# A change to a kernel

A Trainium2 kernel in raw Bass. Each change is traced through the code before it is run; then its result is given, and at the end why.

## The inputs

From the reference program:

~~~python
D_MODEL = 1024
BATCH = 1
SEQ = 1024
DEPTH = 1
HEAD_DIM = 64
D_ATTN = D_MODEL // 2
N_HEADS = D_ATTN // HEAD_DIM
DILATED_GROUPS = ((128, 1), (512, 4), (2048, 16))
N_GROUPS = len(DILATED_GROUPS)
N_QKV = 3 * N_GROUPS * N_HEADS * HEAD_DIM
D_HYENA = D_MODEL // 2
HYENA_ORDER = 2
FILTER_EMB = 33
FILTER_WIDTH = 64
DECAY_TARGET = 1e-2
FAST_DECAY_PCT = 0.3
SLOW_DECAY_PCT = 1.5
N_IN = N_QKV + D_ATTN + 3 * D_HYENA + D_HYENA + 2 * D_MODEL
DEEPNORM_ALPHA = (2 * DEPTH) ** 0.25
DEEPNORM_BETA = (8 * DEPTH) ** -0.25
LN_EPS = 1e-5
D_MIX = D_MODEL
SSM_WIDTH = D_MIX // 2
SSM_GROUP = 16
SSM_GROUPS = SSM_WIDTH // SSM_GROUP
SSM_STATE = 64
MLA_HEADS = 4
QK_NOPE = 128
QK_ROPE = 64
QK_DIM = QK_NOPE + QK_ROPE
V_HEAD = 128
MLA_WIDTH = MLA_HEADS * V_HEAD
Q_LORA = 256
KV_LORA = 128
PLE_DIM = 256
ROPE_THETA = 10000.0
Q_BLOCK = 128
RMS_EPS = 1e-6
DT_MIN = 1e-3
DT_MAX = 1e-1
MAX_POS_OFFSET = 4096
DEEPNORM_ALPHA_2 = (2 * DEPTH) ** 0.25
D_IN = sum(IN_SPLITS)
def setup_inputs(seed=0):
    out = dict(first_inputs(seed))
    for name, value in second_inputs(seed + 1).items():
        if name != "x":
            out[name + "_2"] = value
    return out
def setup_inputs(seed=0):
    import zlib
    import numpy as np
    out = dict(_drawn_inputs(seed))
    spreads = {}
    factors = {'b_ada': 4.304,
     'b_in': 5.459,
     'conv_b': 4.704,
     'filt_bias': 3.695,
     'b_out': 8.0,
     'ln_b': 5.656,
     'ln_emb_b_2': 2.901,
     'a_re_2': 64.0,
     'a_im_2': 64.0,
     'log_dt_2': 64.0,
     'b_re_2': 64.0,
     'b_im_2': 64.0,
     'c_re_2': 64.0,
     'c_im_2': 64.0,
     'w_glu_2': 7.655,
     'b_glu_2': 64.0,
     'q_norm_g_2': 8.0,
     'kv_norm_g_2': 8.0,
     'ln_b_2': 2.841}
    for name, (base, spread) in spreads.items():
        noise = np.random.default_rng([zlib.crc32(name.encode()), seed]).standard_normal(out[name].shape)
        drawn = base * np.exp(spread * noise) if base else spread * noise
        out[name] = __import__('jax').numpy.asarray(drawn.astype(out[name].dtype))
    for name, factor in factors.items():
        out[name] = (out[name] * factor).astype(out[name].dtype)
    return out
~~~

## The kernel

This version passes the check below. Parts that the changes do not touch are left out, as marked.

~~~python
import math
from contextlib import ExitStack
from dataclasses import dataclass
from typing import Callable
import numpy as np
import concourse.bass as bass
from concourse import mybir
fp32 = mybir.dt.float32
fp32r = mybir.dt.float32r
i32 = mybir.dt.int32
ALU = mybir.AluOpType
ACT = mybir.ActivationFunctionType
AX = mybir.AxisListType
P = 128
# ... lines 15 to 17 left out
KT = D // P
NT = S // P
HD = 64
CH = 512
N_QKV = 4608
COL_GATTN = N_QKV
COL_HY = COL_GATTN + CH
COL_R = COL_HY + 4 * CH
# ... lines 26 to 52 left out
def shape_constants():
# ... lines 54 to 63 left out
    out["deltas"] = np.abs(np.linspace(math.log(1e-2) / 1.5, math.log(1e-2) / 0.3, CH, dtype=f32))
# ... lines 65 to 94 left out
        self.PS = self.ctx.enter_context(nc.psum_tensor("banks", [P, 8, 512], fp32))
# ... lines 96 to 104 left out
    def at(self, off, *dims):
        assert off + int(np.prod(dims)) <= ARENA, (off, dims)
        return self.shaped(self.A[:, off:off + int(np.prod(dims))], dims)
# ... lines 108 to 174 left out
def front(K):
    nc, io, PS = K.nc, K.io, K.PS
    flat = lambda banks: banks.rearrange("p a b -> p (a b)")
    tile = lambda slot, i, n=1: K.at(SLOT[slot] + CH * i, n * CH)
    def two(a, b):
        (sa, i), (sb, j) = a, b
        first, step = SLOT[sa] + CH * i, SLOT[sb] + CH * j - SLOT[sa] - CH * i
        assert step >= CH and first + 2 * step <= ARENA
        return K.A[:, first:first + 2 * step].rearrange("p (t c) -> p t c", t=2)[:, :, 0:CH]
    both = lambda slot, i: K.at(SLOT[slot] + CH * i, 2, CH)
# ... lines 185 to 191 left out
    late = K.at(SLOT[5] + 4 * CH, 2, 2, CH)
    gate_row, gate_bias, cond = K.at(SLOT[5] + 7 * CH, 256), K.at(SLOT[5] + 6 * CH, 256), K.at(SLOT[5] + 6 * CH + 256, KT, 32)
    o = HT_HI
    mod = K.at(o, CH); o += CH
    w4_first, bias_first = K.at(SLOT[5], CH), K.at(SLOT[5] + CH, CH)
# ... lines 197 to 202 left out
    w4_late, delta, bias_late, tcol = K.at(o, CH), K.at(o + CH, CH), K.at(o + 2 * CH, CH), K.at(o + 3 * CH, 16)
    w4, bias_rows, h3 = [w4_late, w4_first], [bias_late, bias_first], gate
    z_rows, x1_rows = K.at(SLOT[6], NT, CH), K.at(SLOT[5], NT, CH)
# ... lines 206 to 209 left out
    K.h_parts = [(K.part(f"h{c}_hi", HT_HI + 2 * S * c, 2, S), K.part(f"h{c}_rest", HT + 2 * S * c, 2, S)) for c in range(KT // 2)]
# ... lines 211 to 213 left out
    spilled = nc.dram_tensor("filter_spectra", (2, P, 8 * CH), fp32, kind="Internal").ap()
# ... lines 215 to 220 left out
    def spectrum(order, l):
        if order == 0:
            return K.at(SLOT[1] + 2 * CH * l, 2, CH)
        return K.at(SLOT[2] + 2 * CH * l if l < 4 else SLOT[5] + 2 * CH * (l - 4), 2, CH)
# ... lines 225 to 228 left out
    def inverse_tiles(l):
        slot, i = ((4, 4), (4, 6), (4, 0), (4, 2), (3, 0), (3, 2), (3, 4), (3, 6))[l]
        return K.at(SLOT[slot] + CH * i, 2, CH)
# ... lines 232 to 236 left out
    with ExitStack() as ctx:
# ... lines 238 to 255 left out
        def _(sp):
# ... lines 257 to 286 left out
            def load_filter(a):
                for d in range(2):
                    c0 = a * 1024 + d * CH
                    sp.dma_start(w4[a][HD * d:HD * d + HD, :], io["filt_w4"][0, :, c0:c0 + CH]).then_inc(filt_in, 16)
# ... lines 291 to 313 left out
            sp.dma_start(K.at(SLOT[2], 8 * CH), spilled[0]).then_inc(h1_in, 16)
# ... lines 315 to 317 left out
            sp.dma_start(K.at(SLOT[5], 8 * CH), spilled[1]).then_inc(h1_in, 16)
# ... lines 319 to 333 left out
        def _(pool):
# ... lines 335 to 352 left out
            for n in range(2):
                pool.wait_ge(hs_ready, 4 * (n + 1))
                pool.dma_start(spilled[n], K.at(SLOT[1 + n], 8 * CH)).then_inc(spill_out, 16)
# ... lines 356 to 358 left out
        def _(pe):
# ... lines 360 to 397 left out
            def modulation(pair):
                for i in (2 * pair, 2 * pair + 1):
                    pe.wait_ge(wada_in[i], 16)
                if pair:
                    pe.wait_ge(mod_taken, pair)
                for k in range(KT):
                    for q in range(4):
                        last = nc.tensor.matmul(PS[32 * q:32 * q + 32, 2, 0:256], cond[:, k, :], wada[2 * pair + q // 2][:, k, q % 2 * 256:q % 2 * 256 + 256],
# ... lines 406 to 532 left out
        def _(act):
# ... lines 534 to 548 left out
            def modulation_rows(pair):
                act.wait_ge(mod_done, pair + 1)
                dst = mod[:, pair * 256:(pair + 1) * 256] if pair < 2 else gate_row
                nc.scalar.copy(dst, PS[:, 2, 0:256]).then_inc(mod_taken, 1)
# ... lines 553 to 558 left out
            def take_columns(n):
                act.wait_ge(tr_done, n + 1)
                nc.scalar.copy(hT[:, n % 8, n // 8 * 512:(n // 8 + 1) * 512], PS[:, 4 + n % 3, :]).then_inc(xt_taken, 1)
# ... lines 562 to 568 left out
            def round_h(n):
                h, c = n // 4, n % 4
                half = slice(h * 512, (h + 1) * 512)
# ... lines 572 to 575 left out
                nc.scalar.copy(K.h_parts[c][0][:, :, half], hT[:, 2 * c:2 * c + 2, half]).then_inc(h_hi, 1)
            def take_spectrum(stage, l):
# ... lines 578 to 582 left out
                nc.scalar.copy(K.at(SLOT[1] + 2 * CH * l, 2 * CH), flat(PS[:, 4 + 2 * (l % 2):6 + 2 * (l % 2), :])).then_inc(hs_ready, 1)
            def round_weights(T):
                act.wait_ge(w_in[T % 2], 16 * (T // 2 + 1))
                nc.scalar.copy(w_parts[T % 2][0], w_slots[:, T % 2, :]).then_inc(w_hi, 1)
            def take_rows(T):
# ... lines 588 to 591 left out
                for h in range(2):
                    last = nc.scalar.copy(dst[:, 4 * h:4 * h + 4, c * P:(c + 1) * P], PS[:, 2 * (T % 2) + h, :].rearrange("p (i c) -> p i c", c=P))
                last.then_inc(row_ready, 1)
            def take_projection(T):
# ... lines 596 to 608 left out
                for h in range(2):
                    act.wait_ge(proj_mm, 2 * T + h + 1)
                    half = slice(h * 512, (h + 1) * 512)
                    src = PS[:, 2 * (T % 2) + h, :]
                    if T < GHY:
                        dst = ub if T < X2 else x2[:, T - X2, :]
                        last = nc.scalar.activation(dst[:, half], src, ACT.Identity, bias=hyc[:, T:T + 1], scale=cols1[:, 84 + T:85 + T])
                    elif T < 16:
                        last = nc.scalar.activation(ghy[T - GHY][:, half], src, ACT.Silu, bias=bias)
                    else:
                        t, dst = T - 16, pair_dest[T - 16][:, half]
# ... lines 620 to 625 left out
            def take_inverse(a, l):
# ... lines 627 to 630 left out
                if a == 0:
                    nc.scalar.copy(dst, src).then_inc(iv_ready, 1)
                else:
                    for c in range(2):
                        last = nc.scalar.copy(dst.rearrange("p a (c b) -> p c a b", b=P)[:, 2 * c:2 * c + 2],
# ... lines 636 to 642 left out
            for n, name in enumerate(("filt_b1", "filt_b2", "filt_b3", "filt_freq")):
# ... lines 644 to 703 left out
        def _(dve):
# ... lines 705 to 834 left out
            def rest_of_h(n):
                h, c = n // 4, n % 4
                hi, lo = K.h_parts[c]
                half = slice(h * 512, (h + 1) * 512)
                dve.wait_ge(h_hi, n + 1)
                nc.vector.tensor_tensor(lo[:, :, half], hT[:, 2 * c:2 * c + 2, half], hi[:, :, half].bitcast(fp32), ALU.subtract).then_inc(h_rest, 1)
# ... lines 841 to 865 left out
            b_hy, taps = cols1[:, COL_HY // P:COL_HY // P + 12], [cols1[:, 72 + 12 * j:84 + 12 * j] for j in range(3)]
            axpy(edge[:, :, 0], taps[0], -1.0, b_hy, ALU.mult)
            axpy(edge[:, :, 1], taps[2], -1.0, b_hy, ALU.mult)
            link(nc.vector.tensor_tensor(hyc, taps[1], b_hy, ALU.mult))
# ... lines 870 to 944 left out
            for c in range(4):
                blocks = lambda v: v.rearrange("p (a b) -> p a b", b=P)
                yc = K.at(SLOT[6], 8, CH)[:, :, c * P:(c + 1) * P]
# ... lines 948 to 969 left out
VECS = 1408 + 64
STEPS = VECS + 7 * D
def dilated_attention(K):
    nc, io, PS = K.nc, K.io, K.PS
# ... lines 974 to 1044 left out
    with ExitStack() as ctx:
# ... lines 1046 to 1058 left out
        def _(sp):
# ... lines 1060 to 1086 left out
            for n, v in enumerate((io["b_out"][0], io["ln_g"][0], io["ln_b"][0], io["ln_emb_g_2"], io["ln_emb_b_2"])):
# ... lines 1088 to 1120 left out
        def _(pe):
# ... lines 1122 to 1134 left out
            def value_rows(j, n):
# ... lines 1136 to 1139 left out
                for i, v in enumerate(V_JOBS[n]):
# ... lines 1141 to 1143 left out
            def scores(j, u):
# ... lines 1145 to 1151 left out
                for g in ((1, 2) if strided else (0,)):
                    for h, head in enumerate(heads):
# ... lines 1154 to 1170 left out
            def values(j, u):
# ... lines 1172 to 1179 left out
                for b, v in enumerate(blocks):
# ... lines 1181 to 1241 left out
        def _(act):
            def round_weights(T):
                act.wait_ge(w_in[T % 2], 16 * ((T - TILES - 1) // 2 + 1))
                nc.scalar.copy(w_parts[T % 2][0], w_slots[:, T % 2, :]).then_inc(w_hi, 1)
            def round_branch_weights(m):
# ... lines 1247 to 1249 left out
                nc.scalar.copy(wy_parts[m % 2][0], wy_slots[:, m % 2, :]).then_inc(w_hi, 1)
# ... lines 1251 to 1276 left out
            def take_output(j, q):
                act.wait_ge(pv_done, UNITS * j + 4 * q + 4)
                nc.scalar.copy(oT[:, 1 - q // 2, q % 2 * 512:(q % 2 + 1) * 512], PS[:, 4 + q % 2, :]).then_inc(o_ready, 1)
            round_weights(TILES + 1)
            act.wait_ge(K.yhy_out, 16)
            for j in range(pairs):
# ... lines 1283 to 1301 left out
                if j == 0:
                    act.wait_ge(sel_in, 32)
                    nc.scalar.copy(sel[0:36, :, :], sel_raw[0:36, :, :]).then_inc(sel_ready, 1)
                    act.wait_ge(sel_ready, 1)
                nc.scalar.copy(wrow[0:36, :], flat(PS[0:36, 4:6, :])).then_inc(wrow_hi, 1)
                for n in more[18:20]:
                    take_projection(n)
            def round_branch(raw, parts, c):
                nc.scalar.copy(parts[c][0], raw[c]).then_inc(y_hi, 1)
# ... lines 1311 to 1357 left out
        def _(dve):
# ... lines 1359 to 1452 left out
            for m in range(32):
                k, half = m % 16 // 2, slice(m % 2 * 512, (m % 2 + 1) * 512)
# ... lines 1455 to 1458 left out
                out = merged[:, k, half]
# ... lines 1460 to 1462 left out
                else:
                    gate = gates[k][:, half]
# ... lines 1465 to 1484 left out
            self.statistics(row, h)
        self.link(nc.vector.bn_aggr(st[:, 12:14], st[:, 0:12]))
        self.link(nc.vector.tensor_scalar(st[:, 14:15], st[:, 13:14], 1e-5, None, ALU.add), self.var)
        self.dve.wait_ge(self.std, self.var.n)
        self.link(nc.vector.reciprocal(st[:, 15:16], st[:, 15:16]))
        self.link(nc.vector.scalar_tensor_tensor(row, row, st[:, 12:13], gamma, ALU.subtract, ALU.mult))
        self.link(nc.vector.scalar_tensor_tensor(row, row, st[:, 15:16], beta, ALU.mult, ALU.add), *([final] if final else []))
TC = 8
NCH = S // TC
S5M, QTAP, S5S = VECS, VECS + 4096, 10688
S5T, S5W, S5TMP, S5U, S5X, S5G, S5B = 28032, 32128, 36224, 38272, 42368, 46464, 50560
EARLY = 28544
def output_and_states(K):
    nc, io, PS = K.nc, K.io, K.PS
    vec = K.at(VECS, 5, D)
    xin = K.at(VECS + 5 * D, 2, D)
    work = K.at(VECS + 7 * D, 2, D)
    stat = K.at(S5T, 16)
    gate, merged, ident, cols2 = K.at(GATE, D), K.at(MERGED, KT, S), K.at(IDENT, P), K.at(COLS2, 64)
    wout = K.at(WOUT, KT, D)
    x2r, x2T = K.at(X2R, NT, D), K.at(X2T, KT, S)
    x_class = io["x"][0].rearrange("(n r) d -> n r d", r=8)
    xs = K.at(S5X, 32, TC, 16)
    yg = K.at(S5T, TC, CH)
    QR, QN = K.at(QTAP, 16, 9, 16), K.at(QTAP + 2304, 16, 9, 16)
    Tc, Ts = K.at(S5T, 16, NCH), K.at(S5T + 2048, 16, NCH)
# ... lines 1511 to 1517 stand in the diff
    kB, C = K.at(S5B, 2, 16, 16), K.at(S5B + 512, 2, 16, 16)
    pw, rev = K.at(S5B + 1024, 2, 9, 16), K.at(S5B + 1312, 2, 8, 16)
    braw, dskip = K.at(S5B + 1568, 2, 16, 16), K.at(S5B + 2080, CH)
    o = S5S
    ldt = K.at(STEPS, 32)
    names = ("dt", "arg", "magarg", "kk", "mag", "rho", "den", "nr", "kre", "kim", "ta", "tb", "abre", "abim", "arg2")
    v = {}
    for n in names:
        v[n] = K.at(o, 16); o += 16
    args = K.at(o, 4, 16); o += 64
    trig = K.at(o, 4, 16); o += 64
    assert o <= X2T
    are, aim = cols2[:, 0:16], cols2[:, 16:32]
    wlat, lat, squares, ss = K.at(LATW, KT, 448), K.at(LAT, NT, 448), K.at(LATS + 16, 384), K.at(LATS, NT, 2)
    K.x2_rows = nc.dram_tensor("x2_rows", (P, NT * D), fp32, kind="Internal").ap()
    over_c = lambda a: a.unsqueeze(2).to_broadcast([P, 16, 16])
    y_bank = [2, 3, 4, 5, 6, 7, 2, 3]
    with ExitStack() as ctx:
        s = lambda n: K.sem("os_" + n)
        x_in, mm, t_read, x_used, order = [s("x_in0"), s("x_in1")], s("mm"), s("t_read"), s("x_used"), s("order")
        var, std, row_ready, tr, tr_taken = s("var"), s("std"), s("row"), s("tr"), s("tr_taken")
        rows_out, lat_in, lat_mm, lat_ready = s("rows_out"), s("lat_in"), s("lat_mm"), s("lat")
        wxs_in, b_in, c_in, ds_in, aorder = s("wxs_in"), s("b_in"), s("c_in"), s("ds_in"), s("aorder")
        c_tr, c_ready, xs_mm, xs_ready, u_tr, u_ready = s("c_tr"), s("c_ready"), s("xs_mm"), s("xs_ready"), s("u_tr"), s("u_ready")
        dt_ready, arg_ready, trig_ready = s("dt"), s("arg"), s("trig")
        wt_ready, w_tr, w_ready, kb_ready, k_mm, k_ready, m_clear, toeplitz = s("wt"), s("w_tr"), s("w"), s("kb"), s("k_mm"), s("k"), s("m_clear"), s("toeplitz")
# ... lines 1544 to 1547 left out
        def _(pool):
            pool.wait_ge(w_tr, 8)
            nc.gpsimd.memset(K.at(S5M, 4096), 0.0).then_inc(m_clear, 1)
            second.remainders(pool)
        @block.sync
        def _(sp):
            def load_class(r):
                if r >= 2:
                    sp.wait_ge(x_used, r - 1)
                sp.dma_start(xin[:, r % 2, :], x_class[:, r, :]).then_inc(x_in[r % 2], 16)
            def spill(r):
                sp.wait_ge(row_ready, r + 1)
                sp.dma_start(K.x2_rows[:, r * D:(r + 1) * D], x2r[:, r, :]).then_inc(rows_out, 16)
            load_class(0)
            load_class(1)
            for n, name in enumerate(("b_re_2", "b_im_2")):
                sp.dma_start(braw[:, n, :, :], io[name][0].rearrange("(j g) p c -> (g p) j c", g=2)).then_inc(b_in, 16)
            for n, name in enumerate(("c_re_2", "c_im_2")):
                rows = io[name][0].rearrange("(q g) c p -> (g c) q p", q=4)
                for dup in range(2):
                    sp.dma_start(craw[:, n, :, dup * 64:dup * 64 + 64], rows).then_inc(c_in, 16)
            sp.dma_start(dskip, bcast_rows(io["d_skip_2"][0])).then_inc(ds_in, 16)
            for r in range(2, 4):
                load_class(r)
            sp.dma_start(wxs, io["w_in_2"][0, :, 0:CH].rearrange("(k p) n -> p k n", p=P)).then_inc(wxs_in, 16)
            for r in range(4, NT):
                load_class(r)
                spill(r - 4)
            for r in range(4, NT):
                spill(r)
# ... lines 1578 to 1587 stand in the diff
            def out_rows(r):
                if r >= 2:
                    pe.wait_ge(t_read, r - 1)
                for k in range(KT):
                    if r == 0:
                        pe.wait_ge(K.wout_in[k], 16)
                    for h in range(2):
                        last = nc.tensor.matmul(PS[:, 2 * (r % 2) + h, :], merged[:, k, r:S:8], wout[:, k, h * 512:(h + 1) * 512],
                                                start=(k == 0), stop=(k == KT - 1))
                last.then_inc(mm, 1)
            def to_columns(r):
                pe.wait_ge(row_ready, r + 1)
                for g in range(2):
                    n = 2 * r + g
                    if n >= 4:
                        pe.wait_ge(tr_taken, n - 3)
                    for i in range(4):
                        k = 4 * g + i
                        last = nc.tensor.transpose(PS[:, 4 + n % 4, i * P:(i + 1) * P], x2r[:, r, k * P:(k + 1) * P], ident)
                    last.then_inc(tr, 1)
            def inputs(t):
                if t == 0:
                    pe.wait_ge(wxs_in, 16)
                pe.wait_ge(tr_taken, 2 * t + 2)
                if t < 4:
                    pe.wait_ge(t_read, 7 if t < 2 else 8)
                if t >= 6:
                    pe.wait_ge(xs_ready, t - 5)
                for k in range(KT):
                    last = nc.tensor.matmul(PS[:, t % 6, :], x2T[:, k, t:S:TC], wxs[:, k, :], start=(k == 0), stop=(k == KT - 1))
# ... lines 1618 to 1621 left out
                    to_columns(r - 2)
            inputs(0)
            inputs(1)
            to_columns(NT - 2)
            inputs(2)
            to_columns(NT - 1)
            pe.wait_ge(c_in, 64)
            pe.wait_ge(tr_taken, 2 * NT)
            for n in range(2):
                for q in range(4):
                    last = nc.tensor.transpose(PS[:, 6 + n, q * P:(q + 1) * P], craw[:, n, q, :], ident)
            last.then_inc(c_tr, 1)
            for t in range(3, TC):
                inputs(t)
            pe.wait_ge(xs_ready, TC)
            pe.wait_ge(c_ready, 1)
            for n in range(8):
                q, g2 = n // 2, n % 2
                for i in range(4):
                    g = 2 * (4 * q + i) + g2
                    last = nc.tensor.transpose(PS[:, n, i * P:(i + 1) * P], xs[:, g, :, :], ident)
                last.then_inc(u_tr, 1)
            pe.wait_ge(wt_ready, 1)
            for n in range(8):
                pe.wait_ge(u_ready, n + 1)
                q, ri = n // 2, n % 2
                for i in range(4):
# ... lines 1649 to 1665 stand in the diff
                    for g2 in range(2):
                        half = slice(64 * g2, 64 * g2 + 64)
                        last = nc.tensor.matmul(PS[half, n, i * P:(i + 1) * P], W[:, j, ri, half], U[:, g2, j, :], start=True, stop=True)
                last.then_inc(v_mm, 1)
            def latents(i):
                if i >= 2:
                    pe.wait_ge(lat_ready, i - 1)
                for k in range(KT):
                    last = nc.tensor.matmul(PS[:, i % 2, 0:448], x2T[:, k, i * P:(i + 1) * P], wlat[:, k, :], start=(k == 0), stop=(k == KT - 1))
                last.then_inc(lat_mm, 1)
            def outputs(q):
                pe.wait_ge(h_ready, q + 1)
                if q < 3:
                    pe.wait_ge(v_read, 2 + q)
                else:
                    pe.wait_ge(y_ready, 2)
                out = lambda g2, i: PS[:, y_bank[2 * q + g2], i * P:(i + 1) * P]
                for i in range(4):
                    j = 4 * q + i
                    for g2 in range(2):
                        nc.tensor.matmul(out(g2, i), U[:, g2, j, :], M[:, g2, j, :], start=True, stop=False)
                    for state, taps in ((G[0], QR), (G[1], QN)):
                        for g2 in range(2):
                            half = slice(64 * g2, 64 * g2 + 64)
                            last = nc.tensor.matmul(out(g2, i), state[half, j, :], taps[half, j, 1:9, :], start=False, stop=(taps is QN))
                            if i == 3 and taps is QN:
                                last.then_inc(y_mm, 1)
            pe.wait_ge(lat_in, 16)
            pe.wait_ge(v_read, 1)
            for i in range(4):
                latents(i)
            pe.wait_ge(toeplitz, 16 * TC)
            for q in range(4):
                outputs(q)
                if q < 2:
                    latents(4 + 2 * q)
                    latents(5 + 2 * q)
            second.products(pe)
        @block.scalar
        def _(act):
            def take_columns(r):
                for g in range(2):
                    n = 2 * r + g
                    act.wait_ge(tr, n + 1)
                    nc.scalar.copy(x2T[:, 4 * g:4 * g + 4, r:S:8], PS[:, 4 + n % 4, :].rearrange("p (a b) -> p a b", b=P)).then_inc(tr_taken, 1)
            def deviation(n):
                act.wait_ge(var, n + 1)
                nc.scalar.activation(stat[:, 15:16], stat[:, 14:15], ACT.Sqrt).then_inc(std, 1)
            def take_inputs(t):
                act.wait_ge(xs_mm, t + 1)
                nc.scalar.copy(xs[:, :, t, :], PS[:, t % 6, :].rearrange("p (g c) -> p g c", c=16)).then_inc(xs_ready, 1)
            act.wait_ge(dt_ready, 1)
            nc.scalar.activation(v["dt"], v["dt"], ACT.Exp).then_inc(aorder, 1)
            act.wait_ge(arg_ready, 1)
            nc.scalar.activation(v["mag"], v["magarg"], ACT.Exp)
            nc.scalar.activation(v["rho"], v["magarg"], ACT.Exp, scale=float(TC))
            nc.scalar.activation(trig, args, ACT.Sin).then_inc(trig_ready, 1)
            for r in range(NT):
                if r >= 2:
                    take_columns(r - 2)
                if r >= 1:
                    deviation(2 * r - 1)
                deviation(2 * r)
            take_inputs(0)
            deviation(2 * NT - 1)
            take_inputs(1)
            take_columns(NT - 2)
            take_inputs(2)
            take_columns(NT - 1)
            for t in range(3, TC):
                take_inputs(t)
            for n in range(8):
                act.wait_ge(u_tr, n + 1)
                if n == 0:
                    act.wait_ge(xs_mm, TC)
                nc.scalar.copy(U[:, n % 2, 4 * (n // 2):4 * (n // 2) + 4, :], PS[:, n, :].rearrange("p (a b) -> p a b", b=P)).then_inc(u_ready, 1)
# ... lines 1742 to 1750 stand in the diff
                if i >= 1:
                    act.wait_ge(lat_ready, i)
                nc.scalar.activation(squares[:, 0:256], PS[:, i % 2, 0:256], ACT.Square, accum_out=ss[:, i, 0:1])
                nc.scalar.activation(squares[:, 256:384], PS[:, i % 2, 256:384], ACT.Square, accum_out=ss[:, i, 1:2])
                nc.scalar.copy(lat[:, i, :], PS[:, i % 2, 0:448]).then_inc(lat_ready, 1)
                if i == 0:
                    act.wait_ge(v_mm, 8)
                if i < 4:
                    second.round_columns(i)
                if i == 4:
                    second.round_columns(7)
            for k in range(4, 7):
                second.round_columns(k)
            act.wait_ge(h_ready, 4)
            second.round_weights(act, 0)
            for q in range(4):
                act.wait_ge(y_ready, 2 * q + 2)
                nc.scalar.activation(yg[:, :, q * P:(q + 1) * P].rearrange("p t (g c) -> p g t c", c=16), xs[:, 8 * q:8 * q + 8, :, :],
                                     ACT.Gelu_apprx_tanh).then_inc(gelu_done, 1)
            second.evictions(act)
        @block.vector
        def _(dve):
            chain = Count(order)
            def link(ins, signal=chain):
                signal.by(ins)
                dve.wait_ge(signal.sem, signal.n)
# ... lines 1777 to 1788 left out
            def poles():
# ... lines 1790 to 1795 left out
                link(nc.vector.tensor_scalar(v["arg2"], v["arg"], float(TC), None, ALU.mult))
                for n, (src, quarter) in enumerate(((v["arg"], 0.0), (v["arg"], 0.25), (v["arg2"], 0.0), (v["arg2"], 0.25))):
# ... lines 1798 to 1803 left out
            def powers():
# ... lines 1805 to 1812 left out
                while n < TC:
                    last_power = lambda ri: pw[:, ri, n:n + 1, :].to_broadcast([P, n, 16])
# ... lines 1815 to 1827 left out
            def input_factors():
                dve.wait_ge(b_in, 32)
                complex_product(kB[:, 0, :, :], kB[:, 1, :, :], braw[:, 0, :, :], braw[:, 1, :, :], over_c(v["kre"]), over_c(v["kim"]), small)
            def reversed_powers():
                for ri in range(2):
                    for t in range(TC):
                        chain.by(nc.vector.tensor_copy(rev[:, ri, t, :], pw[:, ri, TC - 1 - t, :]))
# ... lines 1835 to 1863 left out
            complex_product(WTr, WTi, over_s(kB[:, 0, :, :]), over_s(kB[:, 1, :, :]), by_jsc(rev[:, 0, :, :]), by_jsc(rev[:, 1, :, :]), whole,
                            signal=Count(wt_ready))
            dve.wait_ge(c_tr, 1)
            for ri in range(2):
                src = PS[:, 6 + ri, :].rearrange("p (j g c) -> p j g c", g=2, c=16)
                chain.by(nc.vector.tensor_copy(C[0:64, ri, :, :], src[0:64, :, 0, :]))
                last = nc.vector.tensor_copy(C[64:128, ri, :, :], src[64:128, :, 1, :])
                if ri == 1:
# ... lines 1872 to 1875 left out
            for j0 in (0, 8):
                js = slice(j0, j0 + 8)
                over_m = lambda a: a.unsqueeze(2).to_broadcast([P, 8, 9, 16])
                by_jmc = lambda a: a.rearrange("p m j -> p j m")[:, js, :].unsqueeze(3).to_broadcast([P, 8, 9, 16])
                complex_product(QR[:, js, :, :], QN[:, js, :, :], over_m(C[:, 0, js, :]), over_m(C[:, 1, js, :]),
                                by_jmc(pw[:, 0, :, :]), by_jmc(pw[:, 1, :, :]), K.at(S5TMP, 8, 9, 16), negate_imaginary=True,
                                signal=chain if j0 == 0 else Count(kb_ready))
            link(nc.vector.tensor_copy(Ts[:, :, 0], trig[:, 2, :]))
            link(nc.vector.tensor_copy(Tc[:, :, 0], trig[:, 3, :]))
            n = 1
            while n < NCH:
                last_power = lambda a: a[:, :, n - 1:n].to_broadcast([P, 16, n])
                complex_product(Tc[:, :, n:2 * n], Ts[:, :, n:2 * n], Tc[:, :, 0:n], Ts[:, :, 0:n], last_power(Tc), last_power(Ts),
                                K.at(S5TMP, 16, n))
                n *= 2
            dve.wait_ge(u_tr, 8)
            dve.wait_ge(ds_in, 16)
            link(nc.vector.tensor_tensor(xs, xs, dskip.rearrange("p (g c) -> p g c", c=16).unsqueeze(2).to_broadcast([P, 32, TC, 16]), ALU.mult))
            for q in range(4):
                js = slice(4 * q, 4 * q + 4)
                dve.wait_ge(v_mm, 2 * q + 2)
                vr, vi = (PS[:, 2 * q + ri, :].rearrange("p (a b) -> p a b", b=NCH) for ri in range(2))
                c, sn_ = Tc[:, js, :], Ts[:, js, :]
                for n, (a, b) in enumerate(((vr, c), (vi, sn_), (vi, c), (vr, sn_))):
                    ins = nc.vector.tensor_tensor(tmp[:, n, :, :], a, b, ALU.mult)
                    if n < 3:
                        chain.by(ins)
                    else:
                        ins.then_inc(v_read, 1)
                dve.wait_ge(v_read, q + 1)
                tt(tmp[:, 0, :, :], tmp[:, 0, :, :], tmp[:, 1, :, :], ALU.add)
                tt(tmp[:, 2, :, :], tmp[:, 2, :, :], tmp[:, 3, :, :], ALU.subtract)
                if q == 0:
                    dve.wait_ge(toeplitz, 16 * TC)
                for ri in range(2):
                    for i in range(4):
                        j = 4 * q + i
                        chain.by(nc.vector.tensor_tensor_scan(G[ri][:, j, :], v["rho"][:, j:j + 1].to_broadcast([P, NCH]), tmp[:, 2 * ri, i, :], 0.0,
                                                              ALU.mult, ALU.add))
                dve.wait_ge(order, chain.n)
                gr, gi = G[0][:, js, 0:NCH - 1], G[1][:, js, 0:NCH - 1]
                c, sn_ = Tc[:, js, 0:NCH - 1], Ts[:, js, 0:NCH - 1]
                for n, (a, b) in enumerate(((gr, c), (gi, sn_), (gi, c), (gr, sn_))):
                    chain.by(nc.vector.tensor_tensor(tmp[:, n, :, 0:NCH - 1], a, b, ALU.mult))
                dve.wait_ge(order, chain.n)
                chain.by(nc.vector.tensor_tensor(G[0][:, js, 1:NCH], tmp[:, 0, :, 0:NCH - 1], tmp[:, 1, :, 0:NCH - 1], ALU.subtract))
                chain.by(nc.vector.tensor_tensor(G[1][:, js, 1:NCH], tmp[:, 2, :, 0:NCH - 1], tmp[:, 3, :, 0:NCH - 1], ALU.add))
                chain.by(nc.vector.memset(G[0][:, js, 0:1], 0.0))
                nc.vector.memset(G[1][:, js, 0:1], 0.0).then_inc(h_ready, 1)
                dve.wait_ge(h_ready, q + 1)
            for n in range(8):
                q, g2 = n // 2, n % 2
                if n == 4:
                    dve.wait_ge(lat_mm, NT)
                    for k in range(KT):
                        second.rest_of_columns(dve, k)
                dve.wait_ge(y_mm, n + 1)
                for i in range(4):
                    g = 2 * (4 * q + i) + g2
                    dst = xs[:, g, :, :]
                    src = PS[:, y_bank[n], i * P:(i + 1) * P].rearrange("p (t c) -> p t c", c=16)
                    last = nc.vector.tensor_tensor(dst, dst, src, ALU.add)
                last.then_inc(y_ready, 1)
            second.vectors(dve)
# ... lines 1940 to 1955 left out
def project_second(K, gelu_done, y_ready, lat_ready):
    nc, io, PS = K.nc, K.io, K.PS
    ident, cols2, x2T = K.at(IDENT, P), K.at(COLS2, 64), K.at(X2T, KT, S)
    cqT, ckvT, kr_parts = K.at(CQT, 2, S), K.at(CKVT, S), K.part("key_rope", KRT, S)
    K.kr_parts = kr_parts
# ... lines 1961 to 1968 left out
    yg, ygT, ysT, gmT = K.at(YG, TC, CH), K.at(YMT, 4, S), K.at(YST, 4, S), K.at(GMT, 4, S)
# ... lines 1970 to 1977 left out
    w_split = [(K.part(f"p2_w{n}_hi", hi, KT * P), K.part(f"p2_w{n}_rest", raw, KT * P)) for n, (hi, raw) in enumerate(w_places)]
    w_at = lambda T: 0 if T == 0 else 2 - T % 2
    wglu = K.at(SECW + 4 * S, 4, CH)
    places = [S5W + k * S for k in range(4)] + [LATW + k * S for k in range(3)] + [COLUMN7]
    assert COLUMN7 == S5B and COLUMN7 + 2 * S <= S5B + 2080 and S5TMP == YST and LATW + 3 * S <= LAT
    x_parts = [(K.part(f"p2_x{k}_hi", place, S), K.part(f"p2_x{k}_rest", X2T + k * S, S)) for k, place in enumerate(places)]
    y_tr_bank = [0, 1, 2, 3, 6, 7, 0, 1]
    w = io["w_in_2"][0].rearrange("(k p) n -> p k n", p=P)
    col_of = lambda T: CH + T * P if T < 4 else 2 * CH + 448 + (T - 4) * P
# ... lines 1987 to 2016 left out
    def products(pe):
# ... lines 2018 to 2028 left out
        def latent_columns(half):
            pe.wait_ge(rows_ready, 1)
            for n in range(4 * half, 4 * half + 4):
# ... lines 2032 to 2048 left out
        pe.wait_ge(y_ready, 4)
        project(0)
        project(1)
        pe.wait_ge(gelu_done, 4)
        pe.wait_ge(lat_ready, NT)
        for n in range(8):
            c, h = n // 2, n % 2
            if n >= 6:
                pe.wait_ge(y_taken, n - 5)
            for i in range(4):
                last = nc.tensor.transpose(PS[:, y_tr_bank[n], i * P:(i + 1) * P], yg[:, 4 * h + i, c * P:(c + 1) * P], ident)
            last.then_inc(y_tr, 1)
        project(2)
        pe.wait_ge(pos_ready, 1)
        pe.wait_ge(y_taken, 8)
        nc.tensor.transpose(PS[:, 7, 0:NT], posf[0:NT, :], ident[0:NT, 0:NT]).then_inc(pos_tr, 1)
        for n in range(3, 8):
            project(n)
        pe.wait_ge(glu_in, 16)
        pe.wait_ge(pos_taken, 1)
        for n in range(8):
            c, h = n // 2, n % 2
            if n >= 2:
                pe.wait_ge(glu_sig, n - 1)
            for k in range(4):
                last = nc.tensor.matmul(PS[:, 6 + h, :], wglu[:, k, c * P:(c + 1) * P], ygT[:, k, h * 512:(h + 1) * 512], start=(k == 0), stop=(k == 3))
            last.then_inc(glu_mm, 1)
# ... lines 2076 to 2083 stand in the diff
    def round_weights(act, T):
        act.wait_ge(w_in[T % 2], 16 * (T // 2 + 1))
        nc.scalar.copy(w_split[w_at(T)][0], w_raw[w_at(T)]).then_inc(w_hi, 1)
    def evictions(act):
        round_weights(act, 1)
        def take_projection(n):
            T, h = n // 2, n % 2
            if h == 0 and 1 <= T < 7:
                round_weights(act, T + 1)
            act.wait_ge(proj_mm, n + 1)
            dst = (ysT if T < 4 else gmT)[:, T % 4, h * 512:(h + 1) * 512]
            nc.scalar.activation(dst, PS[:, 4 + h, :], ACT.Silu).then_inc(proj_ready, 1)
        def take_latent_columns(n):
            c, h = n // 2, n % 2
            act.wait_ge(l_tr, n + 1)
            dst = (cqT[:, c, :] if c < 2 else ckvT if c == 2 else kr_parts)[:, h * 512:(h + 1) * 512]
            scale = cols2[:, 36 + c:37 + c] if c < 3 else 1.0
            nc.scalar.activation(dst, PS[:, n % 4, :], ACT.Copy, scale=scale).then_inc(l_taken, 1)
        take_projection(0)
        take_projection(1)
        for n in range(8):
            c, h = n // 2, n % 2
            act.wait_ge(y_tr, n + 1)
            dst = ygT[:, c, :].rearrange("p (n t) -> p t n", t=TC)[:, 4 * h:4 * h + 4, :]
            nc.scalar.copy(dst, PS[:, y_tr_bank[n], :].rearrange("p (a b) -> p a b", b=P)).then_inc(y_taken, 1)
        for n in range(2, 8):
            take_projection(n)
# ... lines 2111 to 2131 left out
    def vectors(dve):
# ... lines 2133 to 2138 left out
        def take_rotary_rows(i):
# ... lines 2140 to 2142 left out
            for out, a, b, op in ((0, c, sn, ALU.subtract), (32, sn, c, ALU.add)):
                tt(q1, x[:, :, 0:32], a, ALU.mult)
                tt(q2, x[:, :, 32:64], b, ALU.mult)
                for pair in range(2):
                    ins = nc.vector.tensor_tensor(rope_rows[pair][:, i, :, out:out + 32], q1[:, 2 * pair:2 * pair + 2, :], q2[:, 2 * pair:2 * pair + 2, :], op)
                    if out and pair:
# ... lines 2149 to 2163 left out
        reduced_sine_argument(nc, link, red, ang, kk, 0.25)
        link(nc.vector.memset(t1[:, 0, 0:1], 0.0), args)
        dve.wait_ge(trig_ready, 2)
        for n, width in enumerate((256, 128)):
            link(nc.vector.tensor_scalar(rinv[:, :, n], ss[:, :, n], 1 / width, RMS_EPS, ALU.mult, ALU.add), chain if n == 0 else Count(ms_ready))
        k1, k2 = lat[:, :, 384:416], lat[:, :, 416:448]
        for out, a, b, op in ((0, cos, sin, ALU.subtract), (32, sin, cos, ALU.add)):
            tt(t1, k1, a, ALU.mult)
            tt(t2, k2, b, ALU.mult)
            tt(kr2[:, :, out:out + 32], t1, t2, op)
        link(nc.vector.tensor_copy(kr2[:, :, 64:128], kr2[:, :, 0:64]))
        dve.wait_ge(rms_ready, 1)
        link(nc.vector.reciprocal(rinv, rinv))
        for n, (a, b) in enumerate(((0, 256), (256, 384))):
            tt(lat[:, :, a:b], lat[:, :, a:b], rinv[:, :, n:n + 1].to_broadcast([P, NT, b - a]), ALU.mult,
               chain if n == 0 else Count(rows_ready))
        for n in range(8):
            c, h = n // 2, n % 2
            dve.wait_ge(proj_ready, n + 1)
            dve.wait_ge(y_taken, 8)
            d, y = ysT[:, c, h * 512:(h + 1) * 512], ygT[:, c, h * 512:(h + 1) * 512]
            tt(d, d, y, ALU.mult)
            dve.wait_ge(glu_sig, n + 1)
            nc.vector.tensor_tensor(d, d, sg[:, n % 2, :], ALU.mult).then_inc(ys_ready, 1)
            if n == 4:
                for h in range(2):
# ... lines 2190 to 2197 stand in the diff
QK_SCALE = 192 ** -0.5
def latent_attention(K):
    nc, io, PS = K.nc, K.io, K.PS
    ident = K.at(IDENT, P)
    cqT, ckvT, kr_parts, ymT, gmT = K.at(CQT, 2, S), K.at(CKVT, S), K.kr_parts, K.at(YMT, 4, S), K.at(GMT, 4, S)
    o = ROPE + 512
    orow = K.at(o, NT, P); o += NT * P
    mx, nm, l, rl = (K.at(o + 32 * n, 32) for n in range(4))
    assert o + 128 <= X2T
    def slot(name, base, step):
        return [(K.part(f"ml_{name}{j}_hi", base + step * j, S), K.part(f"ml_{name}{j}_rest", base + step * j + S, S)) for j in range(2)]
    qn, kn, qr = slot("qn", X2T, 4 * S), slot("kn", X2T + 2 * S, 4 * S), slot("qr", SECW, 2 * S)
    vr = K.at(YG, NT, CH)
    wuq, wuk, wuv = K.at(W_UQ, 2, 4, 192), K.at(W_UK, 4, P), K.at(W_UV, 4, P)
    causal, sb, pt = K.at(YGT, S), K.at(YGT + S, 2, S), K.at(SECW + 4 * S, 2, S)
    rope_rows = [K.at(ROPE_ROWS + D * n, NT, 2, 64) for n in range(2)]
    assert SECW + 7 * S <= W_UQ and W_UQ + 1536 <= ARENA
    units = [(h, i) for h in range(MLA_HEADS) for i in range(NT)]
    y_places = [GMT, SECW, GMT + 2 * S, SECW + 2 * S]
    K.y_raw = [K.at(place, 2, S) for place in (YST, YST + 2 * S, YMT, YMT + 2 * S)]
    K.o_raw = [K.at(X2R + 2 * D * i, 2, D) for i in range(4)]
    K.y_parts = [(K.part(f"so_y{i}_hi", y_places[i], 2, S), K.part(f"so_y{i}_rest", place, 2, S))
                 for i, place in enumerate((YST, YST + 2 * S, YMT, YMT + 2 * S))]
    K.o_parts = [(K.part(f"so_o{i}_hi", X2T + 2 * D * i, 2, D), K.part(f"so_o{i}_rest", X2R + 2 * D * i, 2, D)) for i in range(4)]
    LAST = (MLA_HEADS - 1) * NT
    V_BANKS = (0, 1, 2, 3, 6, 7, 2, 3)
# ... lines 2224 to 2248 left out
    with ExitStack() as ctx:
# ... lines 2250 to 2267 left out
        def _(pool):
            for j in range(2):
                nc.gpsimd.memset(qr[j][1][64:128, :].bitcast(fp32), 0.0).then_inc(rest_clear, 1)
            for i in range(2):
                for j, (raw, (hi, lo)) in enumerate(((K.y_raw[i], K.y_parts[i]), (K.o_raw[i], K.o_parts[i]))):
# ... lines 2273 to 2275 left out
        def _(pe):
# ... lines 2277 to 2303 left out
            def project_up(g):
# ... lines 2305 to 2313 left out
                else:
                    for i in range(4):
                        row = rope_rows[h // 2][:, 4 * (n % 2) + i, h % 2, :]
                        for half in (slice(0, 64), slice(64, 128)):
                            last = nc.tensor.matmul(PS[half, 4 + g % 2, i * P:(i + 1) * P], row, ident, start=True, stop=True)
# ... lines 2319 to 2358 left out
        def _(act):
            def take_value_rows(i):
                act.wait_ge(v_mm, i + 1)
                nc.scalar.copy(vr[:, i, :], PS[:, V_BANKS[i], :]).then_inc(v_ready, 1)
            def round_up(g):
                _, h, n, _ = t_jobs[g]
                act.wait_ge(t_done, g + 1)
                nc.scalar.copy(up_parts(h, n)[0], PS[:, 4 + g % 2, :]).then_inc(up_hi, 1)
# ... lines 2367 to 2371 left out
            for step in range(len(units) + 2):
# ... lines 2373 to 2392 left out
                if LAST + 1 <= step < LAST + 5:
                    i, j = divmod(step - LAST - 1, 2)
                    raw, (hi, _) = (K.o_raw[i], K.o_parts[i]) if j else (K.y_raw[i], K.y_parts[i])
                    nc.scalar.copy(hi, raw).then_inc(mix_hi, 1)
        @block.vector
        def _(dve):
# ... lines 2399 to 2402 left out
            def rest_of_up(g):
# ... lines 2404 to 2406 left out
                half = slice(0, 64 if n >= 4 else P)
                nc.vector.tensor_tensor(lo[half, :], PS[half, 4 + g % 2, :], hi[half, :].bitcast(fp32), ALU.subtract).then_inc(t_taken, 1)
# ... lines 2409 to 2418 left out
            for step in range(len(units) + 2):
# ... lines 2420 to 2439 left out
                if step >= 2 and units[step - 2][1] == NT - 1:
                    h = units[step - 2][0]
                    for n, g in enumerate(range(out_job[h], out_job[h] + 2)):
# ... lines 2443 to 2445 left out
def second_output(K):
    nc, io, PS = K.nc, K.io, K.PS
# ... lines 2448 to 2454 left out
    g_parts = [(K.part(f"so_g{k}_hi", X2T + D * k, D), K.part(f"so_g{k}_rest", place, D)) for k, place in enumerate(places)]
# ... lines 2456 to 2463 left out
    with ExitStack() as ctx:
# ... lines 2465 to 2476 left out
        def _(sp):
# ... lines 2478 to 2482 left out
            for n, name in enumerate(("ln_g_2", "ln_b_2")):
# ... lines 2484 to 2576 left out
        def _(act):
            for i in range(2, 4):
                nc.scalar.copy(y_parts[i][0], K.y_raw[i]).then_inc(hi_ready, 1)
                nc.scalar.copy(o_parts[i][0], K.o_raw[i]).then_inc(hi_ready, 1)
            def round_columns(r):
                act.wait_ge(ut, r + 1)
                nc.scalar.copy(u_parts[r % 2][0], flat(PS[:, 2 * (r % 2):2 * (r % 2) + 2, :])).then_inc(u_hi, 1)
            for k in range(KT):
                act.wait_ge(mix_last, k + 1)
                act.wait_ge(wpg_in[k], 16)
                nc.scalar.copy(g_parts[k][0], wpg[k]).then_inc(g_hi, 1)
                if k in (1, 3):
                    round_columns(k // 2)
            def take_side_columns(n):
                act.wait_ge(p_tr, n + 1)
                nc.scalar.copy(p_parts[0][:, n // 2, 4 * (n % 2):4 * (n % 2) + 4, :], PS[:, 6 + n % 2, :].rearrange("p (a b) -> p a b", b=P)).then_inc(p_hi, 1)
            act.wait_ge(wpp_in, 16)
            nc.scalar.copy(wpp_parts[0], wpp).then_inc(wpp_hi, 1)
# ... lines 2595 to 2616 left out
        def _(dve):
# ... lines 2618 to 2623 left out
            for i in range(2, 4):
                for j, (raw, (hi, lo)) in enumerate(((K.y_raw[i], y_parts[i]), (K.o_raw[i], o_parts[i]))):
# ... lines 2626 to 2667 left out
            for h in range(2):
                half = slice(h * 512, (h + 1) * 512)
                dve.wait_ge(sig, NT + h)
                link(nc.vector.tensor_tensor(sg[:, 1, half], PS[:, 6 + h, :], sg[:, 1, half], ALU.mult))
                link(nc.vector.tensor_tensor(row[:, half], row[:, half], sg[:, 1, half], ALU.add))
# ... lines 2673 to 2675 left out
    K = Kernel(nc, io)
# ... lines 2677 to 2703 left out
~~~

## The check

Each version is built for the chip and then run in the instruction-level simulator with its race detector on. The run must end, and the outputs must be finite and agree with the reference within bounds. A version can fail by a data race, a semaphore race, a deadlock, NaN or inf, wrong values, a read of memory that it has not written, or a refusal by the build. The simulator fills memory that was never written with NaN and refuses most reads of bytes that still belong to an earlier tile.

## Change 1, to the kernel above

~~~diff
--- before.py
+++ after.py
@@ -1511,7 +1511,7 @@
     W = K.at(S5W, 16, 2, P)
     M, U = K.at(S5M, 2, 16, P), K.at(S5U, 2, 16, P)
     WTr, WTi = K.at(S5M, 16, 8, 16), K.at(S5M + 2048, 16, 8, 16)
-    wxs, Ksb = K.at(S5U, KT, CH), K.at(S5G, 2, 16, P)
+    wxs, Ksb = K.at(S5U, KT, CH), K.at(S5G, 2, 4, P)
     G = [K.at(S5G, 16, NCH), K.at(S5G + 2048, 16, NCH)]
     tmp = K.at(S5TMP, 4, 4, NCH)
     craw, small = K.at(EARLY, 2, 4, P), K.at(EARLY + 1024, 16, 16)
@@ -1578,10 +1578,12 @@
             sp.wait_ge(rows_out, 16 * NT)
             sp.wait_ge(tr, 2 * NT)
             sp.dma_start(wlat, io["w_in_2"][0, :, 2 * CH:2 * CH + 448].rearrange("(k p) n -> p k n", p=P)).then_inc(lat_in, 16)
-            sp.wait_ge(k_ready, 8)
+            sp.wait_ge(k_ready, 2)
             sp.wait_ge(m_clear, 1)
             for t in range(TC):
-                sp.dma_start(M[16 * t:16 * t + 16, :, :, 16 * t:P], Ksb[0:16, :, :, 0:P - 16 * t]).then_inc(toeplitz, 16)
+                for i in range(4):
+                    sp.dma_start(K.at(S5M, 8, 4, P)[16 * t:16 * t + 16, :, i, 16 * t:P],
+                                 K.at(S5G, 8, P)[32 * i:32 * i + 16, :, 0:P - 16 * t]).then_inc(toeplitz, 16)
             second.loads(sp)
         @block.tensor
         def _(pe):
@@ -1649,17 +1651,19 @@
                     last = nc.tensor.transpose(PS[:, n, i * P:(i + 1) * P], (WTr, WTi)[ri][:, 4 * q + i, :, :], ident)
                 last.then_inc(w_tr, 1)
             pe.wait_ge(kb_ready, 1)
-            for n in range(8):
-                pe.wait_ge(w_ready, n + 1)
-                q, g2 = n // 2, n % 2
+            for g2 in range(2):
+                pe.wait_ge(w_ready, g2 + 1)
                 half = slice(64 * g2, 64 * g2 + 64)
-                for i in range(4):
-                    j = 4 * q + i
-                    nc.tensor.matmul(PS[0:16, n, i * P:(i + 1) * P], kB[half, 0, j, :], QR[half, j, 0:8, :], start=True, stop=False)
-                    last = nc.tensor.matmul(PS[0:16, n, i * P:(i + 1) * P], kB[half, 1, j, :], QN[half, j, 0:8, :], start=False, stop=True)
+                for q in range(4):
+                    for ri, taps in enumerate((QR, QN)):
+                        for i in range(4):
+                            j = 4 * q + i
+                            pair = K.at(S5B + 256 * ri + 16 * j, 32)[half, :]
+                            last = nc.tensor.matmul(PS[32 * i:32 * i + 32, g2, q * P:(q + 1) * P], pair, taps[half, j, 0:8, :],
+                                                    start=(ri == 0), stop=(ri == 1))
                 last.then_inc(k_mm, 1)
             for n in range(8):
-                pe.wait_ge(k_ready, n + 1)
+                pe.wait_ge(w_ready if n >= 2 else k_ready, n + 1)
                 q, ri = n // 2, n % 2
                 for i in range(4):
                     j = 4 * q + i
@@ -1742,9 +1746,9 @@
             for n in range(8):
                 act.wait_ge(w_tr, n + 1)
                 nc.scalar.copy(W[:, 4 * (n // 2):4 * (n // 2) + 4, n % 2, :], PS[:, n, :].rearrange("p (a b) -> p a b", b=P)).then_inc(w_ready, 1)
-            for n in range(8):
-                act.wait_ge(k_mm, n + 1)
-                nc.scalar.copy(Ksb[0:16, n % 2, 4 * (n // 2):4 * (n // 2) + 4, :], PS[0:16, n, :].rearrange("p (a b) -> p a b", b=P)).then_inc(k_ready, 1)
+            for g2 in range(2):
+                act.wait_ge(k_mm, g2 + 1)
+                nc.scalar.copy(Ksb[:, g2, :, :], PS[:, g2, :].rearrange("p (a b) -> p a b", b=P)).then_inc(k_ready, 1)
             act.wait_ge(rows_out, 16 * NT)
             for i in range(NT):
                 act.wait_ge(lat_mm, i + 1)
@@ -2076,8 +2080,8 @@
             project(8 + n)
             if n in (3, 4):
                 latent_columns(n - 3)
-            if n >= 5:
-                for i in ((0, 1), (2, 3, 4), (5, 6, 7))[n - 5]:
+            if n in (5, 6):
+                for i in range(4 * n - 20, 4 * n - 16):
                     rotary_rows(i)
     def round_columns(k):
         nc.scalar.copy(x_parts[k][0], x2T[:, k, :]).then_inc(x_hi, 1)
@@ -2190,8 +2194,8 @@
                     dve.wait_ge(l_taken, 7 + h)
                     rows = kr_parts[64:128, h * 512:(h + 1) * 512]
                     nc.vector.tensor_tensor(rows, PS[64:128, 2 + h, :], rows.bitcast(fp32), ALU.subtract).then_inc(key_rest, 1)
-            if n >= 5:
-                for i in ((0, 1), (2, 3, 4), (5, 6, 7))[n - 5]:
+            if n in (5, 6):
+                for i in range(4 * n - 20, 4 * n - 16):
                     take_rotary_rows(i)
     return SecondProjection(loads, remainders, products, round_columns, round_weights, evictions, rest_of_columns, vectors)
 MLA_HEADS, ROPE_D = 4, 64
~~~

### Trace

1. The hunks, in order.
   - `Ksb` shrinks from `K.at(S5G, 2, 16, P)` to `K.at(S5G, 2, 4, P)`.
   - On the sync queue, the `k_ready` wait goes from 8 to 2. The 8 Toeplitz DMAs become `TC * 4` DMAs, each adding 16 to `toeplitz`.
   - On the tensor queue, the K products go into partitions 32i..32i+31 of banks 0 and 1 with a 32-column stationary operand. `k_mm` now counts 2. The V loop waits on `w_ready` for n >= 2.
   - On the scalar queue, two full-bank copies into `Ksb` replace eight, so `k_ready` counts 2.
   - Tensor and vector sides of `project_second`: rotary rows are split 4+4 at n = 5, 6 instead of 2+3+3 at n = 5, 6, 7.

2. `Ksb` and its addresses. `K.at(S5G, 2, 4, P)` holds 1024 columns, element (g2, q, c) at g2*512 + q*128 + c. The DMA source `K.at(S5G, 8, P)` has index g2*4+q, which is the same layout. The destination `K.at(S5M, 8, 4, P)[.., :, i, ..]` has element ((g2*4+q)*4+i)*128, and `M` has (g2*16 + 4q+i)*128, which is equal. Partitions 32i..32i+15 hold j = 4q+i. For t = 0 the run is 128 columns; for t = 7 it is 16, into rows 112..127, columns 112..127. Shapes agree at [16, 8, 128-16t]. The addressing is right.

3. The stationary operand `K.at(S5B + 256 * ri + 16 * j, 32)[half, :]`. `kB` element (ri, j, c) is at 256ri + 16j + c, so the first 16 columns are `kB[:, ri, j]`. The next 16 are a neighbour's and only feed rows 32i+16..32i+31, which no DMA reads. The worst case is ri = 1, j = 15: columns 496..527, of which 512..527 are `C[:, 0, 0, :]`. Both halves of `C` are written by the vector copies, and `kb_ready` follows the products that read `C`. No unwritten bytes are read.

4. Operand legality and PSUM. The output starts at partitions 0, 32, 64, 96 with 32 columns; the contraction is 64 rows at 0 or 64. Those are starts the Trainium skill's TensorE page allows for tile positions. Is accumulation kept?
   - For q = 0, ri = 0 each of four quadrants is opened with `start`, then ri = 1 adds. For q = 1 `start` clears the bits of bank g2 in that quadrant, but the q = 0 group there is finished and its data stays.
   - Within one bank the row tile is constant (half g2) and only column tiles differ; bank 1 takes the other row tile. No two row tiles share a bank.
   - The four quadrants times four q fill the whole bank, so the full `PS[:, g2, :]` copy reads only written data.

5. Bank reuse. Bank 0 held W transpose n = 0, bank 1 held n = 1; `pe.wait_ge(w_ready, g2 + 1)` covers both. V matmul n = 0 or 1 waits `k_ready` n+1, after the Ksb copy of that bank. For n = 2..7 the bank still holds W transpose n until copy n, and `pe.wait_ge(w_ready ..., n + 1)` covers both the bank and the W columns read. For n = 0, 1 those W columns were covered by the earlier waits. `w_ready` reaches 8, `k_ready` reaches 2; no wait exceeds its total.

6. Who still waits on the old counts? `k_mm`: scalar waits for 1 and 2, matched by two increments. `k_ready`: sync waits 2. `toeplitz`: the DMAs are now 8 × 4 = 32, final value 32 × 16 = 512. The printed consumers are:
   - tensor: `pe.wait_ge(toeplitz, 16 * TC)`, i.e. 128, before `outputs(0)`;
   - vector: `if q == 0: dve.wait_ge(toeplitz, 16 * TC)`, i.e. 128, before the scans that write `G`.
   Neither line stands in the diff. Before, 128 was the total of 8 DMAs; now it is a quarter.

7. What meets the 128? The sync engine issues all 32 DMAs with no wait between them, so all can be in flight. The Trainium skill's DMA page says that a DMA's engines finish independently, completion is not FIFO per issuing engine, and in-flight DMAs sharing a semaphore fill one another's count. With `sem >= 128` of 512, any mix of part-finished DMAs can satisfy it. So the wait can be met by different increments, and names no particular data.

8. What follows the waits?
   - The vector engine writes `G[0]` at S5G..S5G+2047. `G[0][:, 0]` to `G[0][:, 7]` lie over the 1024 columns of `Ksb`, which 24 or more DMAs may still read. Chunk q = 0 writes columns 0..511, i.e. g2 = 0 of `Ksb`, with no other ordering in sight.
   - The tensor engine reads `M[:, g2, j, :]`, while DMAs for late t (e.g. t = 7, rows 112..127) may not have landed; those rows hold the memset zeros. Its `h_ready` wait leads back only to the vector engine's own 128.
   So data conflicts follow the loose wait. Even if the first 8 DMAs alone were to meet the count, they cover only t = 0 and 1.

9. `m_clear` and the memset: `pool.wait_ge(w_tr, 8)` stays, and sync waits `m_clear` 1 before the DMAs, so the clearing is ordered ahead of every Toeplitz write. That closes.

10. Rotary rows: n = 5 gives `range(0, 4)`, n = 6 gives `range(4, 8)`, identical on both engines, all eight rows once. The bodies of `rotary_rows` and much of `take_rotary_rows` (banks and semaphores) are left out, so their hand-over is not judged. In any case this is much later than step 6.

11. Weighing. The re-layout itself is consistent in addresses, accumulation and bank order. The certain fault is the stale `16 * TC` threshold on `toeplitz` against 512 in increments. The first instruction to meet it is a wait that many combinations of in-flight DMA increments can satisfy, a semaphore race. The data races on `Ksb`/`G` and on `M` come just after it and are the second candidate. The kernel elsewhere gives separately awaited concurrent DMAs separate semaphores (`K.wout_in[k]`, `wpg_in[k]`), which agrees with such partial waits being refused. The forecast is a semaphore race at the `toeplitz` wait.

Verdict before the run: it fails with a semaphore race (chance of passing: 3 in 100).

### Result

The version failed with a semaphore race.

~~~text
SemaphoreRace: DVE (I-11996) waits for semaphore $150 os_toeplitz >= 128, which can be met by SP (I-9755) (incremented it to 16), SP (I-9756) (incremented it to 32), SP (I-9757) (incremented it to 48), SP (I-9758) (incremented it to 64), SP (I-9759) (incremented it to 80), SP (I-9760) (incremented it to 96), SP (I-9761) (incremented it to 112), SP (I-9762) (incremented it to 128) and also by SP (I-9770) (incremented it to 256), SP (I-9771) (incremented it to 272), SP (I-9772) (incremented it to 288), SP (I-9773) (incremented it to 304), SP (I-9774) (incremented it to 320), SP (I-9775) (incremented it to 336), SP (I-9776) (incremented it to 352), SP (I-9777) (incremented it to 368): on hardware the wait may pass after either.
~~~

## Trying a fix

Steps 6 and 7 found this. `os_toeplitz >= 128` is the vector wait for `16 * TC`, but the 32 DMAs raise it to 512, so SP (I-9755) to SP (I-9762) or later ones can meet it. Both printed consumers need 16 * 4 * TC = 512, the full count, before G or M is touched.

~~~diff
--- before.py
+++ after.py
@@ -1699,5 +1699,5 @@
             for i in range(4):
                 latents(i)
-            pe.wait_ge(toeplitz, 16 * TC)
+            pe.wait_ge(toeplitz, 64 * TC)
             for q in range(4):
                 outputs(q)
@@ -1911,5 +1911,5 @@
                 tt(tmp[:, 2, :, :], tmp[:, 2, :, :], tmp[:, 3, :, :], ALU.subtract)
                 if q == 0:
-                    dve.wait_ge(toeplitz, 16 * TC)
+                    dve.wait_ge(toeplitz, 64 * TC)
                 for ri in range(2):
                     for i in range(4):
~~~

Each wait now needs every increment, so only all 32 DMAs landed can meet it: `Ksb` is read out before the scans write `G`, and `M` is complete before the tensor engine reads it. No deadlock arises, since the DMAs depend only on `k_ready` and `m_clear`, both upstream. The remaining risk is the regrouped rotary rows, whose banks and waits stand in left-out lines and were not reached by the failed run. Chance of passing: 86 in 100.

The patched version passed the check.

The run confirms the two raised waits together and, for the simulator, the rotary rows; the patched version was not run on a chip. The patch cures the fault and keeps the whole change: each of the 32 DMAs reads `Ksb` and writes `M`, so neither wait asks for more than it needs. "The DMAs depend only on `k_ready` and `m_clear`" is false: `sp.wait_ge(rows_out, 16 * NT)` and `sp.wait_ge(tr, 2 * NT)` also precede them. No run tested the tensor wait alone.

## Why change 1 failed

A wait on a semaphore that DMAs share must count every increment that is ordered neither after the wait nor after the increments that the wait counts. Here all 32 DMAs are issued with no wait between them and none is ordered after either consumer's wait, so the count must be their total, 512. The message shows two sets of increments that can meet 128, and the Trainium skill's DMA page says that DMAs in flight on one semaphore can fill one another's count. In the kernel before the change, `16 * TC` was that total, which protected both waits. A chip could be harmed: the scans may write `G[0]` over `Ksb` while it is still read, and `outputs` may read `M` before its blocks land.

The trace in hindsight. Step 6 decided it, and steps 7 and 8 gave the reason and the damage. The result confirms the vector engine's wait as the one named; the matching tensor wait is not named but was repaired with it. The patched version settles for the simulator the re-layout of steps 2 to 5 and the rotary split of step 10, which rested partly on left-out lines.

To carry over. When one DMA is split into several on the same semaphore, recount the total and raise every wait that stands for the whole transfer to that total, on each engine that waits. A partial count among DMAs that can all be in flight names no data; it is sound only where the increments left out are ordered after the wait or after the ones it counts.
